# A change to a kernel

A Trainium2 kernel in Tile. Each change is traced through the code before it is run; then its result is given, and at the end why.

## The inputs

From the reference program:

~~~python
D_MODEL = 1024
BATCH = 1
SEQ = 256
DEPTH = 1
N_META = 16
EPS = 1e-6
BLOCK = 128
D_RNN = D_MODEL
RG_BLOCKS = 8
RG_BS = D_RNN // RG_BLOCKS
CONV_W = 4
RG_C = 8.0
MLA_HEADS = 16
Q_LORA = 384
KV_LORA = 256
QK_NOPE = 64
QK_ROPE = 32
V_DIM = 64
ROPE_BASE = 10000.0
PEER_HEADS = 8
PEER_NKEYS = 128
PEER_EXPERTS = PEER_NKEYS * PEER_NKEYS
PEER_QDIM = 256
PEER_TOPK = 16
IN_SIZES = (D_RNN, D_RNN, Q_LORA, KV_LORA, QK_ROPE, D_MODEL, D_MODEL)
IN_SPLITS = tuple(int(s) for s in np.cumsum(IN_SIZES)[:-1])
D_IN = int(sum(IN_SIZES))
DEPTH_2 = 2
N_A_LAYERS = DEPTH_2 // 2
N_B_LAYERS = DEPTH_2 - N_A_LAYERS
HEAD_DIM = 64
SB_HEADS = D_MODEL // HEAD_DIM
SWA_Q_HEADS = D_MODEL // HEAD_DIM
SWA_KV_HEADS = 4
SWA_GROUP = SWA_Q_HEADS // SWA_KV_HEADS
WINDOW = 128
Q_BLOCK = 128
D_FF = 2816
ROPE_THETA = 10000.0
RMS_EPS = 1e-6
FFN_RES_SCALE = 0.5
_drawn_inputs = setup_inputs
def setup_inputs(seed=0):
    out = dict(first_inputs(seed))
    for name, value in second_inputs(seed + 1).items():
        if name != "x":
            out[name + "_2"] = value
    return out
def setup_inputs(seed=0):
    import zlib
    import numpy as np
    out = dict(_drawn_inputs(seed))
    spreads = {}
    factors = {'norm1_g': 3.878,
     'rg_ba': 8.0,
     'rg_bx': 7.241,
     'q_norm_g': 7.607,
     'kv_norm_g': 7.747,
     'final_g': 4.714,
     'ffn1_norm_2': 4.788,
     'mix_norm_2': 3.901,
     'ffn2_norm_2': 5.967,
     'kv_norm_2': 8.0,
     'swa_sinks_2': 53.056,
     'final_norm_2': 8.289}
    for name, (base, spread) in spreads.items():
        noise = np.random.default_rng([zlib.crc32(name.encode()), seed]).standard_normal(out[name].shape)
        drawn = base * np.exp(spread * noise) if base else spread * noise
        out[name] = __import__('jax').numpy.asarray(drawn.astype(out[name].dtype))
    for name, factor in factors.items():
        out[name] = (out[name] * factor).astype(out[name].dtype)
    return out
~~~

## The kernel

This version passes the check below. Parts that the changes do not touch are left out, as marked.

~~~python
from contextlib import ExitStack
import numpy as np
import concourse.bass as bass
import concourse.tile as tile
from concourse import mybir
F32 = mybir.dt.float32
F32R = mybir.dt.float32r
U32 = mybir.dt.uint32
AF = mybir.ActivationFunctionType
OP = mybir.AluOpType
AX = mybir.AxisListType
PSUM = bass.MemoryType.PSUM
D = 1024
KB = 8
NM = 16
S = 256
T = NM + S
EPS = 1e-6
NEG = -1e30
HEADS = 16
# ... lines 21 to 32 stand in the diff
               ("kvn", 2), ("norm2", 8), ("f10", 8), ("mix0", 8), ("f20", 8), ("kvn2", 8), ("f11", 8),
               ("mix1", 8), ("f21", 8), ("tiny", 1)):
    PV[_n] = (_off, _w)
    _off += _w
# ... lines 37 to 43 stand in the diff
C1 = {}
_off = 0
for _n, _w in (("csq", 256), ("mask", T)):
    C1[_n] = (_off, _w)
    _off += _w
NC1 = _off
C2 = {}
_off = 0
for _n, _w in (("tri", 128), ("smask", 128), ("perm", 128), ("cos", 256), ("sin", 256), ("mask", 384)):
# ... lines 53 to 76 stand in the diff
    def g(self, n, k=None):
        o, w = PV[n]
        return self.pv[:, o:o + w] if k is None else self.pv[:, o + k:o + k + 1]
# ... lines 80 to 111 stand in the diff
        self.pump(i)
        self.ci += 1
# ... lines 114 to 120 stand in the diff
    def lin_b(self, ps, w, c0, xT, nk, n0, n1):
        self.lin_bs([(ps, w)], c0, xT, nk, n0, n1)
    def lin_bs(self, pairs, c0, xT, nk, n0, n1, ks=None):
        mm = self.nc.tensor.matmul
        xhi, xlo = xT
        for k in ks or range(nk):
            s = slice(c0 + k * 128, c0 + (k + 1) * 128)
            for ps, (whi, wlo) in pairs:
                mm(ps, whi[:, s], xhi[:, k, n0:n1], start=(k == 0), stop=False)
                mm(ps, whi[:, s], xlo[:, k, n0:n1], start=False, stop=False)
                mm(ps, wlo[:, s], xhi[:, k, n0:n1], start=False, stop=(k == nk - 1))
    def row_a(self, acc, w, xT, k, first, last):
        mm = self.nc.tensor.matmul
        whi, wlo = w
        xhi, xlo = xT
        for tb in range(2):
            t = slice(tb * 128, (tb + 1) * 128)
            for h in range(2):
                mm(acc[tb * 2 + h], xhi[:, k, t], whi[:, h * 512:(h + 1) * 512], start=first, stop=False)
            for h in range(2):
                mm(acc[tb * 2 + h], xhi[:, k, t], wlo[:, h * 512:(h + 1) * 512], start=False, stop=False)
            for h in range(2):
                mm(acc[tb * 2 + h], xlo[:, k, t], whi[:, h * 512:(h + 1) * 512], start=False, stop=last)
    def acc4(self):
        return [self.ps.tile([128, 512], F32, name="acc", tag="acc") for _ in range(4)]
    def bank(self, n=512, p=128):
        t = self.ps.tile([128, 512], F32, name="b", tag="b")
        return t[:p, :n]
    def split(self, hi, lo, src, scale=None):
        nc = self.nc
        if scale is None:
            nc.scalar.activation(hi, src, AF.Copy)
            nc.vector.tensor_sub(out=lo, in0=src, in1=hi.bitcast(F32))
        else:
            nc.scalar.activation(hi, src, AF.Identity, scale=scale)
            nc.vector.scalar_tensor_tensor(lo, src, scale, hi.bitcast(F32), op0=OP.mult, op1=OP.subtract)
    def tail(self, acc, rows):
        mm = self.nc.tensor.matmul
        n = len(rows)
        for i in range(4):
            t = slice((i // 2) * 128, (i // 2) * 128 + 128)
            c = slice((i % 2) * 512, (i % 2) * 512 + 512)
            for j, ((whi, wlo), (xhi, xlo), k) in enumerate(rows):
                mm(acc[i], xhi[:, k, t], whi[:, c], start=False, stop=False)
                mm(acc[i], xhi[:, k, t], wlo[:, c], start=False, stop=False)
                mm(acc[i], xlo[:, k, t], whi[:, c], start=False, stop=j == n - 1)
    def rstd(self, r, a, b, p=128):
        nc = self.nc
        nc.gpsimd.tensor_scalar(r, a, b, EPS, op0=OP.add, op1=OP.add)
        nc.gpsimd.tensor_tensor(out=r, in0=r, in1=self.c("half")[:p, 0:1], op=OP.pow)
    def diag(self, pool, r, tb):
        d = pool.tile([128, 128], F32, name=f"dg{tb}", bufs=1)
        self.nc.vector.tensor_scalar(d, self.ident, r, None, op0=OP.mult)
        return d
    def residual(self, pool, h, acc, scale, final=None, ahead=False):
# ... lines 176 to 181 left out
        dg = []
        for tb in range(2):
            q, t, r1, r12 = (r[:, 2 * i + tb:2 * i + tb + 1] for i in range(4))
            for i in (2 * tb, 2 * tb + 1):
# ... lines 186 to 191 left out
                if final:
                    hg, g = final
                    nc.vector.tensor_mul(out=hg[i], in0=h[:, tb, s], in1=g[i % 2])
                    nc.scalar.activation(acc[i], hg[i], AF.Square, scale=1.0 / 32, accum_out=s2[:, i:i + 1])
                if i == 2:
                    self.losplits(self.li)
                    dg.append(self.diag(pool, r[:, 6:7], 0))
            a, b = slice(2 * tb, 2 * tb + 1), slice(2 * tb + 1, 2 * tb + 2)
            if final:
                nc.gpsimd.tensor_scalar(q, ss[:, a], ss[:, b], EPS, op0=OP.add, op1=OP.add)
                nc.gpsimd.tensor_add(out=t, in0=s2[:, a], in1=s2[:, b])
                nc.gpsimd.tensor_scalar(t, q, EPS, t, op0=OP.mult, op1=OP.add)
                nc.gpsimd.tensor_tensor(out=r12, in0=t, in1=self.c("half")[:, 0:1], op=OP.pow)
            else:
                self.rstd(r12, ss[:, a], ss[:, b])
        dg.append(self.diag(pool, r[:, 7:8], 1))
        if ahead:
            self.pump(self.ci, 1)
            self.losplits(self.ci + 1)
        return dg, r
    def to_T(self, outs, x, dg, by_k=False):
        nc = self.nc
        bk = [self.ps.tile([128, 512], F32, name=n, tag=n) for n in ("b", "b", "acc", "acc", "acc", "acc")]
        p = [bk[k][:, :S] if k < 6 else bk[k - 2][:, S:2 * S] for k in range(KB)]
        order = [(tb, k) for tb in range(2) for k in range(KB)]
        for tb, k in sorted(order, key=lambda o: o[::-1]) if by_k else order:
            xb = x[2 * tb + k // 4][:, (k % 4) * 128:(k % 4 + 1) * 128]
            nc.tensor.matmul(p[k][:, tb * 128:tb * 128 + 128], xb, dg[tb], start=True, stop=True)
        def out(hi, lo, gain):
            for k in range(KB):
                self.split(hi[:, k, :], lo[:, k, :], p[k], gain[:, k:k + 1])
        (hi, lo), gain = outs[0]
        out(hi, lo, gain)
# ... lines 225 to 228 left out
    def bcast(self, dst, src, n):
        self.nc.scalar.dma_start(out=dst, in_=bass.AP(tensor=src.tensor, offset=src.offset, ap=[[0, 128], [1, n]]))
    def plan_block1(self):
        A, p = self.A, self.plan
        for i in range(22):
            p.append(A["w_in"][i])
        for i in range(2):
            p.append(A["w_v"][i])
        for i in range(8):
            p.append(A["w_qk"][i])
            p.append(A["w_in"][22 + 2 * i])
            p.append(A["w_in"][23 + 2 * i])
        for n in ("w_attn_out", "w_rnn_out"):
            for i in range(8):
                p.append(A[n][i])
        for k in range(8):
            p.append(A["w_out"][k * 128:(k + 1) * 128, :])
    def block1(self, h, spool):
        nc, tc, A = self.nc, self.tc, self.A
        mm = nc.tensor.matmul
        with ExitStack() as ctx:
# ... lines 250 to 255 stand in the diff
            def T1(name, shape, dt=F32):
                n = shape[0] * shape[1]
                t = big.tile([128, KB * T], dt, name=name, tag="t8")[:, :n]
                return t.rearrange("p (a b) -> p a b", b=shape[1])
            def W1(n=T):
# ... lines 261 to 263 left out
            nc.sync.dma_start(out=self.cst, in_=A["cst"])
# ... lines 265 to 267 left out
            self.prefetch(-2)
            c1 = one.tile([128, NC1], F32, name="c1")
# ... lines 270 to 274 left out
            self.prefetch(0)
# ... lines 276 to 285 left out
            hs = self.halves(h)
            def sums(i, x, acc, dve):
                c = sq[:x.shape[0], i // 2, (i % 2) * 512:(i % 2) * 512 + 512]
                if dve:
                    nc.vector.scalar_tensor_tensor(c, x, 1.0 / 1024, x, op0=OP.mult, op1=OP.mult, accum_out=acc)
                else:
                    nc.scalar.activation(c, x, AF.Square, scale=1.0 / 32, accum_out=acc)
            for i in range(2):
                sums(i, hm[:, i * 512:i * 512 + 512], ss[:16, 4 + i:5 + i], i)
            self.rstd(rm, ss[:16, 4:5], ss[:16, 5:6], 16)
            nc.vector.tensor_scalar(dm, self.ident[:16, :16], rm, None, op0=OP.mult)
            pm = self.bank(128)
            for k in range(KB):
                mm(pm[:, k * 16:k * 16 + 16], hm[:, k * 128:k * 128 + 128], dm, start=True, stop=True)
            for i in range(4):
                sums(i, hs[i], ss[:, i:i + 1], i % 2)
                if i % 2:
                    self.rstd(r[:, i // 2:i // 2 + 1], ss[:, i - 1:i], ss[:, i:i + 1])
            dg = [self.diag(sm, r[:, tb:tb + 1], tb) for tb in range(2)]
            n1m = W1(128).rearrange("p (a b) -> p a b", b=16)
            nc.vector.tensor_tensor(out=n1m, in0=pm.rearrange("p (a b) -> p a b", b=16),
                                    in1=g1[:, :, None].to_broadcast([128, KB, 16]), op=OP.mult)
# ... lines 308 to 316 left out
            CB = ((ckv, 2, 256, T, self.g("kvn"), ckvT, ((0, 128), (128, 128), (256, 16))),
# ... lines 318 to 334 left out
                nc.gpsimd.tensor_tensor(out=cs, in0=cs, in1=self.c("half")[:, 0:1].to_broadcast([128, 5]), op=OP.pow)
# ... lines 336 to 344 left out
            def cnorm2mm(ds):
                ps = []
# ... lines 347 to 353 left out
            def cnorm3(i, p):
                src, nb, n, width, gain, dst, tbs = CB[i]
# ... lines 356 to 361 left out
            def cnorm4(i, ys):
                hi, lo = CB[i][5]
# ... lines 364 to 396 left out
            for c in range(KB):
# ... lines 398 to 405 left out
                elif c == 3:
                    cp = cnorm2mm(ds)
# ... lines 408 to 431 left out
            for hf in range(2):
                whi, wlo = self.chunk()
# ... lines 434 to 475 left out
            def rnn_scan(c):
                u = W1()
                nc.gpsimd.tensor_mul(out=u, in0=rr[:, c, :], in1=iy[:, c, :])
                hs = W1()
# ... lines 480 to 483 left out
            st = {}
# ... lines 485 to 495 left out
                p = self.ps.tile([128, 512], F32, name="acc", tag="acc")[:, :T]
# ... lines 497 to 505 left out
                p = self.ps.tile([128, 512], F32, name="acc", tag="acc")
# ... lines 507 to 537 left out
            def pv(hh):
# ... lines 539 to 541 left out
                if hh % 2 == 0:
                    st["o"] = self.ps.tile([128, 512], F32, name="acc", tag="acc")
# ... lines 544 to 580 left out
            ya = [self.ps.tile([128, 512], F32, name="acc", tag="acc")[:, :S] for _ in range(2)]
            ya = list(zip(ya, self.chunks(2)))
# ... lines 583 to 591 left out
            for c in range(KB):
                if c < 2:
                    p = ya[c][0]
                else:
                    p = self.bank(S)
                    self.lin_b(p, self.chunk(), 0, oT, KB, 0, S)
# ... lines 598 to 601 left out
                self.split(hrT[0][:, c, :], hrT[1][:, c, :], gel[:, c, :])
                nc.vector.tensor_mul(out=sg[1][:, c, :], in0=p, in1=sg[1][:, c, :])
            mT = (T8("mhi", F32R, S), T8("mlo", F32R, S))
            for c in range(KB):
                p = self.bank(S)
                self.lin_b(p, self.chunk(), 0, hrT, KB, 0, S)
# ... lines 608 to 610 left out
                self.split(mT[0][:, c, :], mT[1][:, c, :], t)
            acc = self.acc4()
            for k in range(KB - 3):
                self.row_a(acc, self.chunk(), mT, k, k == 0, False)
            self.tail(acc, [(w, mT, KB - 3 + i) for i, w in enumerate(self.chunks(3))])
            return self.residual(spool, h, acc, 1.0, ahead=True)[0]
# ... lines 617 to 623 stand in the diff
            p.append(A["peer_wq"][2 * hd + 1])
# ... lines 625 to 631 stand in the diff
            p.append(V[b * 128:(b + 1) * 128, :])
# ... lines 633 to 662 stand in the diff
                if hd == 0:
                    self.lin_bs(list(zip(ps, self.chunks(2))), 0, x2T, KB, 0, S)
# ... lines 665 to 674 stand in the diff
                        c = tb * 256 + j * 128
                        mm(p[:, c:c + 128], qs[j][:, tb * 128:(tb + 1) * 128], keys[:, j, :], start=True, stop=True)
                nc.scalar.activation(s.rearrange("p a b -> p (a b)"), p, AF.Copy)
                units += [unit(hd, s, (0,)), unit(hd, s, (1,))] if hd == 0 else [unit(hd, s, (0, 1))]
            def top16(vals, idx, src, scr):
                nc.vector.max(out=vals[:, 0:8], in_=src)
                nc.vector.max_index(out=idx[:, 0:8], in_max=vals[:, 0:8], in_values=src)
                nc.vector.match_replace(out=scr, in_to_replace=vals[:, 0:8], in_values=src, imm_value=-3e38)
                yield
# ... lines 684 to 756 stand in the diff
                    if cur[0] is None:
                        if not units:
                            return
                        cur[0] = units.pop(0)
                    if next(cur[0], "end") == "end":
                        cur[0] = None
            u, owed = 0, 0.0
            for hd in range(8):
                query(hd, units)
                owed += 2 * PACE
                for _ in range(QB):
                    ublock(u)
                    u += 1
# ... lines 770 to 776 stand in the diff
                topk_step(int(owed))
# ... lines 778 to 813 stand in the diff
            rows = []
            for i, w in enumerate(self.chunks(3)):
# ... lines 816 to 822 stand in the diff
            hs = self.halves(h)
            for tb in range(2):
                q, r1 = r[:, tb:tb + 1], r[:, 4 + tb:5 + tb]
                nc.gpsimd.tensor_tensor(out=r1, in0=q, in1=self.c("half")[:, 0:1], op=OP.pow)
                for i in (2 * tb, 2 * tb + 1):
                    nc.gpsimd.tensor_scalar(hs[i], hg[i], r1, 1.0, op0=OP.mult, op1=OP.mult)
            return xT
    def plan_ffn(self, l, f):
        A, p = self.A, self.plan
        wi, wo = A[f"ffn{f}_in"][l], A[f"ffn{f}_out"][l]
        for j in range(NF):
            p.append(wi[2 * j])
            p.append(wi[2 * j + 1])
            if 2 <= j < NF - 1:
                p.append(wo[(j - 2) * 128:(j - 1) * 128, :])
        for j in range(NF - 3, NF):
            p.append(wo[j * 128:(j + 1) * 128, :])
    def plan_block2(self):
        A, p = self.A, self.plan
        self.b2 = len(p)
        self.plan_ffn(0, 1)
        for k in range(8):
            p.append(A["sb_v"][k])
        for c in range(8):
            p.append(A["sb_qk"][c])
            p.append(A["sb_qk"][8 + c])
        for k in range(8):
            p.append(A["sb_o"][k * 128:(k + 1) * 128, :])
        self.plan_ffn(0, 2)
        for i in range(2):
            p.append(A["kv_k"][i])
        for i in range(2):
            p.append(A["kv_v"][i])
        self.plan_ffn(1, 1)
        for i in range(8):
            p.append(A["swa_q"][i])
        for k in range(8):
            p.append(A["swa_o"][k])
        self.plan_ffn(1, 2)
    def xT(self, pool, tag="x"):
        return tuple(pool.tile([128, KB, S], F32R, name=tag + n) for n in ("hi", "lo"))
    def ffn(self, sm, h, xT):
        nc = self.nc
        acc = None
        hT = {}
        for j in range(NF):
            pg, pu = self.bank(S), self.bank(S)
            if j == 0:
                self.lin_bs(list(zip((pg, pu), self.chunks(2))), 0, xT, KB, 0, S)
            else:
                self.lin_b(pg, self.chunk(), 0, xT, KB, 0, S)
                self.lin_b(pu, self.chunk(), 0, xT, KB, 0, S)
# ... lines 875 to 877 left out
            hi = sm.tile([128, 1, S], F32R, name="fhi", bufs=4)
            lo = sm.tile([128, 1, S], F32R, name="flo", bufs=4)
# ... lines 880 to 888 left out
        acc = self.acc4()
# ... lines 890 to 894 left out
    def stick(self, pool, sm, xT, cc):
        nc = self.nc
        mm = nc.tensor.matmul
        v = pool.tile([128, 2, D], F32, name="sbv")
        oT = self.xT(pool, "o")
        acc = self.acc4()
# ... lines 901 to 908 left out
        NG = 4
        qk, Z, E, LB = {}, {}, {}, {}
        def X(c):
# ... lines 912 to 922 left out
                p = self.ps.tile([128, 512], F32, name="acc", tag="acc")[:, :384]
# ... lines 924 to 999 left out
    def shared_kv(self, sm, xT, cc, kT, v, more):
        nc = self.nc
        mm = nc.tensor.matmul
        ts = []
        ps = [self.bank(S), self.bank(S)]
# ... lines 1005 to 1010 left out
        ps = [self.bank(S), self.bank(S)]
        for i in range(2):
            whi, wlo = self.chunk()
# ... lines 1014 to 1021 left out
        for tb in range(2):
# ... lines 1023 to 1025 left out
    def swa(self, pool, sm, xT, cc, kT, v, sinks):
        nc = self.nc
        mm = nc.tensor.matmul
        oT = self.xT(pool, "o")
        st = {}
        RNG = ((0, 0, 128), (1, 128, 384))
        def X(*cs):
            ps = [self.bank(S) for _ in cs]
            ws = self.chunks(2) if len(cs) == 2 else [self.chunk()]
            self.lin_bs(list(zip(ps, ws)), 0, xT, KB, 0, S)
            for c, p in zip(cs, ps):
                st["t", c] = sm.tile([128, S], F32, name="rt")
# ... lines 1038 to 1051 left out
        def score(i):
            c, half = divmod(i, 2)
# ... lines 1054 to 1073 left out
        def weights(i):
# ... lines 1075 to 1077 left out
            for j, c0, c1 in RNG:
                nc.vector.tensor_scalar(s[:, c0:c1], s[:, c0:c1], mx[:, 4 + j:5 + j], None, op0=OP.mult)
        def transp(i):
            s, mx = st.pop(("s", i))
            p = self.bank(384)
            for j in range(3):
                nc.tensor.transpose(p[:, j * 128:(j + 1) * 128], s[:, j * 128:(j + 1) * 128], self.ident)
            pt = sm.tile([128, 384], F32, name="e", bufs=12)
            nc.scalar.activation(pt, p, AF.Copy)
            st["p", i] = pt
        def pv(c):
            tag = "acc" if c < KB - 3 else "b"
            po = self.ps.tile([128, 512], F32, name=tag, tag=tag)
            for half in range(2):
                grp = 2 * (c // 4) + half
                pt = st.pop(("p", 2 * c + half))
                vc = slice(grp * 64, grp * 64 + 64)
                o = po[half * 64:half * 64 + 64, :S]
                mm(o, v[:, 0, vc], pt[:, 0:256], start=True, stop=False)
                mm(o[:, 128:256], v[:, 1, vc], pt[:, 256:384], start=False, stop=True)
            self.split(oT[0][:, c, :], oT[1][:, c, :], po[:, :S])
        rows = self.out_proj(oT)
        FILL = {KB - 1: (1, 1), KB: (1, 1), KB + 1: (1, 0)}
        for c in range(KB + 3):
# ... lines 1102 to 1106 left out
            if c == 0:
                X(0, 1)
            elif c + 1 < KB:
                X(c + 1)
# ... lines 1111 to 1116 left out
            for _ in range(before):
# ... lines 1118 to 1124 left out
            for _ in range(after):
                next(rows)
            if c < KB:
                R1(c)
        return next(rows)
    def block2(self, h, out, xT):
# ... lines 1131 to 1142 stand in the diff
            nc.gpsimd.dma_start(out=c2, in_=A["c2"])
            cc = {n: c2[:, o:o + w] for n, (o, w) in C2.items()}
            sinks = one.tile([128, HEADS], F32, name="sinks")
            self.bcast(sinks, A["sinks"], HEADS)
            kT = one.tile([128, 2, S], F32, name="swk")
            v = one.tile([128, 2, 256], F32, name="swv")
            def norm(acc, scale, *gains):
                dg, _ = self.residual(sm, h, acc, scale)
                outs = [(self.xT((self.xs, pool)[i], "xo"[i]), self.g(g)) for i, g in enumerate(gains)]
                more = self.to_T(outs, self.halves(h), dg)
# ... lines 1153 to 1164 left out
            self.bcast(gain, A["final_norm"], D)
# ... lines 1166 to 1168 left out
            for i in range(4):
                tb, s = i // 2, slice((i % 2) * 512, (i % 2) * 512 + 512)
                nc.vector.scalar_tensor_tensor(h[:, tb, s], acc[i], 0.5, h[:, tb, s], op0=OP.mult, op1=OP.add)
                nc.scalar.activation(acc[i], h[:, tb, s], AF.Square, scale=1.0 / 32, accum_out=ss[:, i:i + 1])
                nc.vector.tensor_mul(out=hg[:, tb, s], in0=h[:, tb, s], in1=gain[:, s])
# ... lines 1174 to 1177 left out
                nc.scalar.activation(hg[:, tb, :512], hg[:, tb, :512], AF.Copy, scale=r)
                nc.sync.dma_start(out=out[tb * 128:(tb + 1) * 128, :512], in_=hg[:, tb, :512])
                nc.vector.tensor_scalar(hg[:, tb, 512:], hg[:, tb, 512:], r, None, op0=OP.mult)
                nc.scalar.dma_start(out=out[tb * 128:(tb + 1) * 128, 512:], in_=hg[:, tb, 512:])
def build(ctx, tc, A):
    net = Net(ctx, tc, A)
    net.plan_block1()
    net.plan_peer()
    net.plan_block2()
    ctx.enter_context(tc.manual_schedule())
# ... lines 1188 to 1198 stand in the diff
    return np.ascontiguousarray(w.reshape(k // 128, 128, n // 128, 128).transpose(2, 1, 0, 3).reshape(n // 128, 128, k))
def _cols(v):
    return np.asarray(v).reshape(-1, 128).T
def layouts(I):
    f = np.float32
    I = {k: np.asarray(v) for k, v in I.items()}
# ... lines 1205 to 1223 left out
    L["keys1"], L["keys2"] = (np.ascontiguousarray(I[n][0].T) for n in ("peer_keys1", "peer_keys2"))
    L["peer_u"] = np.ascontiguousarray(I["peer_u"][0].reshape(128, 128, 8, 128).transpose(0, 3, 2, 1).reshape(128, 128, 1024))
    L["peer_v"] = I["peer_v"][0]
    for n in (1, 2):
        wi = I[f"ffn{n}_w_in_2"]
        L[f"ffn{n}_in"] = np.stack([_blk(np.stack([w[:, :FF].reshape(D, NF, 128), w[:, FF:].reshape(D, NF, 128)], 2)
# ... lines 1230 to 1238 left out
    order = np.array([(2 * (c // 4) + half) * 4 + c % 4 for c in range(8) for half in range(2)])
    L["swa_q"] = _blk(I["swa_w_q_2"][0].reshape(D, 16, 64)[:, order].reshape(D, D))
    L["swa_o"] = np.ascontiguousarray(I["swa_w_o_2"][0].reshape(16, 64, D)[order].reshape(8, 128, D))
    L["final_g"], L["final_norm"], L["sinks"] = I["final_g"], I["final_norm_2"], I["swa_sinks_2"].reshape(-1)
    pv = dict(norm1=I["norm1_g"], convw=I["conv_w"], convb=I["conv_b"], ba=I["rg_ba"], bx=I["rg_bx"],
              lam=I["rg_lambda"], qn=I["q_norm_g"], kvn=I["kv_norm_g"], norm2=I["norm2_g"],
              f10=I["ffn1_norm_2"][0], mix0=I["mix_norm_2"][0], f20=I["ffn2_norm_2"][0], kvn2=I["kv_norm_2"],
              f11=I["ffn1_norm_2"][1], mix1=I["mix_norm_2"][1], f21=I["ffn2_norm_2"][1])
# ... lines 1247 to 1254 stand in the diff
    cos, sin = np.cos(ang), np.sin(ang)
    cos2, sin2 = np.concatenate([cos, cos]), np.concatenate([-sin, sin])
    zz = np.zeros((64, T), f)
    causal = np.where(i[None, :] <= i[:, None], f(0), f(NEG))
    c1 = dict(csq=np.concatenate([np.ones((64, S), f), cos2[:, NM:], sin2[:, NM:]]),
              mask=np.concatenate([np.zeros((128, 144), f), causal], 1))
    L["krot"] = np.concatenate([np.concatenate([zz, cos2, cos2]), np.concatenate([zz, sin2, sin2])], 1)
    L["c1"] = np.ascontiguousarray(np.concatenate([c1[n] for n in C1], 1))
    inv = np.power(f(10000.0), -np.arange(32, dtype=f) / f(32))
    ang = np.arange(S, dtype=f)[None, :] * inv[:, None]
    cos, sin = np.cos(ang), np.sin(ang)
    perm = np.zeros((128, 128), f)
    perm[i, (i // 64) * 64 + (i % 64 + 32) % 64] = 1
    c2 = dict(tri=(i[:, None] > i[None, :]).astype(f), smask=(i[:, None] < i[None, :]).astype(f), perm=perm,
# ... lines 1269 to 1272 left out
def kernel(**inputs):
    import concourse.bacc as bacc
    from concourse.bass_utils import run_bass_kernel_spmd
    arrays = layouts(inputs)
    nc = bacc.Bacc("TRN2", target_bir_lowering=False, num_devices=1)
    A = {n: nc.dram_tensor(n, a.shape, mybir.dt.from_np(a.dtype), kind="ExternalInput").ap() for n, a in arrays.items()}
    A["G"] = nc.dram_tensor("coef", (128 * 128 * S, 1), F32, kind="Internal").ap()
    A["out"] = nc.dram_tensor("out", (S, D), F32, kind="ExternalOutput").ap()
    with tile.TileContext(nc) as tc:
        with ExitStack() as ctx:
            build(ctx, tc, A)
    r = run_bass_kernel_spmd(nc, [arrays], core_ids=[0])
    return r.results[0]["out"].reshape(1, S, D)
~~~

## The check

Each version is built for the chip and then run in the instruction-level simulator with its race detector on. The run must end, and the outputs must be finite and agree with the reference within bounds. A version can fail by a data race, a semaphore race, a deadlock, NaN or inf, wrong values, a read of memory that it has not written, or a refusal by the build. The simulator fills memory that was never written with NaN and refuses most reads of bytes that still belong to an earlier tile. Tile gives a tile its slot at its first write; tiles of one tag take their slots in the order in which the code first writes them, while other ready work may be reordered; a deadlock over slots is found when the kernel is built.

## Change 1, to the kernel above

~~~diff
--- before.py
+++ after.py
@@ -21,12 +21,13 @@
 FF = 2816
 NF = FF // 128
 EXP_BLOCKS = 128
-RING = 49
-PACE = 1.75
-QB = 7
+NU1 = 66
+NU2 = 28
+PACE = 1.7
+QB = 6
 BURST = 1.4
-NBURST = 16
-GB = 4
+NBURST = 14
+NG = S // 4
 PV = {}
 _off = 0
 for _n, _w in (("norm1", 8), ("convw", 32), ("convb", 8), ("ba", 8), ("bx", 8), ("lam", 8), ("qn", 3),
@@ -37,7 +38,7 @@
 NPV = _off
 CST = {}
 _off = 0
-for _n, _w in (("ident", 128), ("ones", 128), ("iota16", 16), ("tok", 2), ("half", 2)):
+for _n, _w in (("ident", 128), ("ones", 128), ("iota", 128), ("half", 2)):
     CST[_n] = (_off, _w)
     _off += _w
 NCST = _off
@@ -53,24 +54,41 @@
     C2[_n] = (_off, _w)
     _off += _w
 NC2 = _off
+class Slots:
+    def __init__(self):
+        self.all, self.occ, self.clock = [], {}, 0
+    def add(self, ap, until=1 << 30):
+        self.all.append([ap, until, self.clock])
+    def take(self, j):
+        free = [s for s in self.all if j < s[1] and not any(o is s for o in self.occ.values())]
+        if not free:
+            return None
+        s = min(free, key=lambda s: (s[1], s[2]))
+        self.occ[j] = s
+        return s[0]
+    def free(self, j):
+        self.clock += 1
+        self.occ.pop(j)[2] = self.clock
 class Net:
     def __init__(self, ctx, tc, A):
         self.tc, self.nc, self.A = tc, tc.nc, A
         self.base = ctx.enter_context(tc.tile_pool(name="base", bufs=1))
-        self.raws = ctx.enter_context(tc.tile_pool(name="raws", bufs=5))
-        self.his = ctx.enter_context(tc.tile_pool(name="his", bufs=4))
-        self.los = ctx.enter_context(tc.tile_pool(name="los", bufs=4))
         self.ps = ctx.enter_context(tc.tile_pool(name="ps", bufs=4, space=PSUM))
         self.plan, self.di, self.si, self.li, self.ci = [], 0, 0, 0, 0
         self.raw, self.hi, self.lo = {}, {}, {}
-        self.RA, self.SA, self.bufs, self.lim = 5, 3, 4, None
-        self.pools = [(self.his, self.los)]
+        self.rs, self.hs, self.ls = Slots(), Slots(), Slots()
+        self.places(self.base, 2, 4, 4)
+        self.RA, self.SA, self.done = 6, 3, 0
         self.b2 = 1 << 30
-        self.side = []
         self.cst = self.base.tile([128, NCST], F32, name="cst")
         self.pv = self.base.tile([128, NPV], F32, name="pv")
         self.ident = self.c("ident")
         self.ones = self.c("ones")
+    def places(self, pool, nr, nh, nl, until=1 << 30):
+        for n, k, sl in (("raw", nr, self.rs), ("whi", nh, self.hs), ("wlo", nl, self.ls)):
+            for i in range(k):
+                dt = F32 if n == "raw" else F32R
+                sl.add(pool.tile([128, 1024], dt, name=f"{n}{i}", bufs=1), until)
     def c(self, n):
         o, w = CST[n]
         return self.cst[:, o:o + w]
@@ -80,32 +98,45 @@
     def pump(self, i, ahead=None):
         nc = self.nc
         ahead = self.SA if ahead is None else ahead
+        while self.done < min(i, self.ci):
+            self.hs.free(self.done)
+            self.ls.free(self.done)
+            self.done += 1
         self.prefetch(i)
-        lim = len(self.plan) if self.lim is None else self.lim
         self.losplits(max(i, self.si - 1))
-        while self.si < min(i + ahead + 1, lim, self.di):
+        while self.si < min(i + ahead + 1, self.di):
             j = self.si
             self.losplits(j - 1)
-            hp, lp = self.pools[0 if j < self.b2 or (j - self.b2) % 6 < 4 else 1]
-            self.hi[j] = hp.tile([128, 1024], F32R, name="whi")
-            self.lo[j] = lp.tile([128, 1024], F32R, name="wlo")
-            nc.scalar.activation(self.hi[j], self.raw[j], AF.Copy)
+            t = self.hs.take(j)
+            if t is None:
+                assert j > i
+                break
+            self.hi[j] = t
+            nc.scalar.activation(t, self.raw[j], AF.Copy)
             self.si += 1
             if j <= i:
                 self.losplits(j)
+        self.prefetch(i)
     def prefetch(self, i):
         nc = self.nc
         while self.di < min(i + self.RA, len(self.plan)):
             j = self.di
-            self.raw[j] = self.raws.tile([128, 1024], F32, name="raw")
-            nc.sync.dma_start(out=self.raw[j], in_=self.plan[j])
+            t = self.rs.take(j)
+            if t is None:
+                break
+            self.raw[j] = t
+            nc.sync.dma_start(out=t, in_=self.plan[j])
             self.di += 1
-            if self.side and j >= 10:
-                self.side.pop(0)()
     def losplits(self, n):
         while self.li <= n and self.li < self.si:
             j = self.li
-            self.nc.vector.tensor_sub(out=self.lo[j], in0=self.raw.pop(j), in1=self.hi[j].bitcast(F32))
+            t = self.ls.take(j)
+            if t is None:
+                assert j > self.ci
+                break
+            self.lo[j] = t
+            self.nc.vector.tensor_sub(out=t, in0=self.raw.pop(j), in1=self.hi[j].bitcast(F32))
+            self.rs.free(j)
             self.li += 1
     def chunk(self):
         i = self.ci
@@ -114,7 +145,7 @@
         return self.hi.pop(i), self.lo.pop(i)
     def chunks(self, n):
         i = self.ci
-        self.pump(i, self.bufs - 1)
+        self.pump(i, 5)
         self.losplits(i + n - 1)
         self.ci += n
         return [(self.hi.pop(j), self.lo.pop(j)) for j in range(i, i + n)]
@@ -250,6 +281,7 @@
             one = ctx.enter_context(tc.tile_pool(name="b1one", bufs=1))
             big = ctx.enter_context(tc.tile_pool(name="b1big", bufs=10))
             sm = ctx.enter_context(tc.tile_pool(name="b1sm", bufs=2))
+            self.places(one, 3, 0, 0, self.p1)
             def T8(name, dt=F32, n=T):
                 t = big.tile([128, KB, T], dt, name=name, tag="t8")
                 return t if n == T else t[:, :, :n]
@@ -617,7 +649,7 @@
     def plan_peer(self):
         A, p = self.A, self.plan
         V = A["peer_v"]
-        self.vplan = []
+        self.p1 = len(p)
         u = 0
         for hd in range(8):
             p.append(A["peer_wq"][2 * hd])
@@ -625,7 +657,7 @@
             for _ in range(QB):
                 p.append(A["peer_u"][u])
                 u += 1
-        while u < 2 * RING:
+        while u < NU1 + NU2:
             p.append(A["peer_u"][u])
             u += 1
         for b in range(EXP_BLOCKS):
@@ -633,30 +665,48 @@
             if u < EXP_BLOCKS:
                 p.append(A["peer_u"][u])
                 u += 1
-    def zero_g(self, pool):
-        nc = self.nc
-        z = pool.tile([128, 512], F32, name="zeros")
-        nc.gpsimd.memset(z, 0.0)
-        gv = self.A["G"].rearrange("(a p f) o -> a p (f o)", p=128, f=512)
-        for a in range(64):
-            self.side.append(lambda a=a: nc.sync.dma_start(out=gv[a], in_=z))
     def peer(self, h, dg, spool):
         nc, tc, A = self.nc, self.tc, self.A
         mm = nc.tensor.matmul
-        G = A["G"]
         with ExitStack() as ctx:
             one = ctx.enter_context(tc.tile_pool(name="p1", bufs=1))
-            sm = ctx.enter_context(tc.tile_pool(name="psm", bufs=2))
-            acts = ctx.enter_context(tc.tile_pool(name="pact", bufs=RING))
-            tk = ctx.enter_context(tc.tile_pool(name="ptk", bufs=1))
+            wctx = ctx.enter_context(ExitStack())
+            ring = one.tile([128, EXP_BLOCKS, S], F32, name="ring")
+            work = wctx.enter_context(tc.tile_pool(name="p2", bufs=1)).tile([128, 2560], F32, name="work")
+            top = ring[:, 112:, :].rearrange("p a b -> p (a b)")
+            used = [0, 0]
+            def carve(shape, dt=F32, src=0):
+                n = int(np.prod(shape))
+                t = (top, work)[src][:, used[src]:used[src] + n]
+                used[src] += n
+                assert used[src] <= (4096, 2560)[src]
+                t = t if dt == F32 else t.bitcast(dt)
+                names = "abcde"[:len(shape)]
+                return t.rearrange(f"p ({' '.join(names)}) -> p {' '.join(names)}", **dict(zip(names, shape)))
             x2T = self.xT(self.xs)
             self.to_T([(x2T, self.g("norm2"))], self.halves(h), dg)
-            keys = one.tile([128, 2, 128], F32, name="keys")
-            nc.scalar.dma_start(out=keys[:, 0, :], in_=A["keys1"])
-            nc.scalar.dma_start(out=keys[:, 1, :], in_=A["keys2"])
-            spacer = one.tile([1, 1], F32, name="spacer")
-            io16 = self.c("iota16")
-            scat = []
+            hd_ = A["G"][0:128 * 2048, :].rearrange("(p f) o -> p (f o)", f=2048)
+            h_ = h.rearrange("p a b -> p (a b)")
+            nc.gpsimd.dma_start(out=hd_, in_=h_)
+            back = self.b2 - 12
+            self.rs.add(h[:, 0, :], back)
+            for b in (100, 104, 108):
+                self.rs.add(ring[:, b:b + 4, :].rearrange("p a b -> p (a b)"), self.p1 + 16 + NU1)
+            keys = carve((2, 128))
+            nc.gpsimd.dma_start(out=keys[:, 0, :], in_=A["keys1"])
+            nc.gpsimd.dma_start(out=keys[:, 1, :], in_=A["keys2"])
+            iota = self.c("iota")
+            io16 = iota[:, :16]
+            res = carve((3, 2, 128))
+            qt = [carve((S,)) for _ in range(3)]
+            sct = [carve((2, 256)) for _ in range(2)]
+            t12, i12f, pqf = (carve((2, 2, 16)) for _ in range(3))
+            i12, pq = (carve((2, 2, 16), U32) for _ in range(2))
+            scr = carve((256,), F32, 1)
+            cand = carve((16, 16), F32, 1)
+            sel = carve((2, 16), U32, 1)
+            sums = carve((16,), F32, 1)
+            oh = carve((2, 2, 16, 16), F32, 1)
             def query(hd, units):
                 qs = []
                 ps = [self.bank(S), self.bank(S)]
@@ -665,10 +715,10 @@
                 for p in ps:
                     if hd:
                         self.lin_b(p, self.chunk(), 0, x2T, KB, 0, S)
-                    q = sm.tile([128, S], F32, name="q", bufs=3)
-                    nc.scalar.activation(q, p, AF.Copy)
-                    qs.append(q)
-                s = sm.tile([128, 2, 256], F32, name="sc", bufs=2)
+                    qt.append(qt.pop(0))
+                    nc.scalar.activation(qt[-1], p, AF.Copy)
+                    qs.append(qt[-1])
+                s = sct[hd % 2]
                 p = self.bank(512)
                 for tb in range(2):
                     for j in range(2):
@@ -684,73 +734,52 @@
                 nc.vector.max(out=vals[:, 8:16], in_=scr)
                 nc.vector.max_index(out=idx[:, 8:16], in_max=vals[:, 8:16], in_values=scr)
                 yield
+            late = []
             def unit(hd, s, tbs):
-                t12 = tk.tile([128, 2, 2, 16], F32, name="t12")
-                i12 = tk.tile([128, 2, 2, 16], U32, name="i12")
-                i12f = tk.tile([128, 2, 2, 16], F32, name="i12f")
-                scr = tk.tile([128, 256], F32, name="scr")
-                ts = tk.tile([128, 2, 16], F32, name="ts")
-                sel = tk.tile([128, 2, 16], U32, name="sel")
+                hk = slice(hd * 16, hd * 16 + 16)
                 for tb in tbs:
                     for j in range(2):
                         yield from top16(t12[:, tb, j, :], i12[:, tb, j, :], s[:, tb, j * 128:(j + 1) * 128], scr[:, :128])
-                    cand = tk.tile([128, 16, 16], F32, name="cand")
                     nc.vector.tensor_add(out=cand, in0=t12[:, tb, 0, :, None].to_broadcast([128, 16, 16]),
                                          in1=t12[:, tb, 1, None, :].to_broadcast([128, 16, 16]))
                     yield
-                    yield from top16(ts[:, tb, :], sel[:, tb, :], cand.rearrange("p a b -> p (a b)"), scr)
-                gg = sm.tile([128, 2, 16], F32, name="gg", bufs=3)
-                t = slice(tbs[0], tbs[-1] + 1)
-                n = len(tbs)
-                nc.vector.tensor_sub(out=gg[:, t], in0=ts[:, t], in1=ts[:, t, 0:1].to_broadcast([128, n, 16]))
-                nc.scalar.activation(gg[:, t], gg[:, t], AF.Exp)
-                nc.vector.tensor_copy(out=i12f[:, t], in_=i12[:, t])
-                pqf = tk.tile([128, 2, 2, 16], F32, name="pqf")
-                pq = tk.tile([128, 2, 2, 16], U32, name="pq")
-                nc.vector.tensor_scalar(pq[:, t, 0, :], sel[:, t], 4, None, op0=OP.logical_shift_right)
-                nc.vector.tensor_scalar(pq[:, t, 1, :], sel[:, t], 15, None, op0=OP.bitwise_and)
-                nc.vector.tensor_copy(out=pqf[:, t], in_=pq[:, t])
-                yield
-                ex = tk.tile([128, 2, 2, 16], F32, name="ex")
-                for tb in tbs:
+                    yield from top16(res[:, 2, tb, hk], sel[:, tb, :], cand.rearrange("p a b -> p (a b)"), scr)
+                    while late:
+                        late.pop(0)()
+                    nc.vector.tensor_copy(out=i12f[:, tb], in_=i12[:, tb])
+                    nc.vector.tensor_scalar(pq[:, tb, 0, :], sel[:, tb], 4, None, op0=OP.logical_shift_right)
+                    nc.vector.tensor_scalar(pq[:, tb, 1, :], sel[:, tb], 15, None, op0=OP.bitwise_and)
+                    nc.vector.tensor_copy(out=pqf[:, tb], in_=pq[:, tb])
+                    nc.vector.tensor_tensor(out=oh[:, tb].rearrange("p j a b -> p (j a) b"),
+                                            in0=pqf[:, tb].rearrange("p j a -> p (j a)")[:, :, None].to_broadcast([128, 32, 16]),
+                                            in1=io16[:, None, :].to_broadcast([128, 32, 16]), op=OP.is_equal)
                     for j in range(2):
-                        oh = tk.tile([128, 16, 16], F32, name="oh")
-                        nc.vector.tensor_tensor(out=oh, in0=pqf[:, tb, j, :, None].to_broadcast([128, 16, 16]),
-                                                in1=io16[:, None, :].to_broadcast([128, 16, 16]), op=OP.is_equal)
-                        nc.vector.tensor_mul(out=oh, in0=oh, in1=i12f[:, tb, j, None, :].to_broadcast([128, 16, 16]))
-                        nc.vector.tensor_reduce(out=ex[:, tb, j, :], in_=oh, axis=AX.X, op=OP.add)
-                        yield
-                sums = tk.tile([128, 2], F32, name="sums")
-                nc.vector.tensor_reduce(out=sums[:, t], in_=gg[:, t], axis=AX.X, op=OP.add)
-                nc.vector.reciprocal(sums[:, t], sums[:, t])
-                nc.vector.tensor_mul(out=gg[:, t], in0=gg[:, t], in1=sums[:, t, None].to_broadcast([128, n, 16]))
-                ad = sm.tile([128, 2, 16], U32, name="ad", bufs=3)
-                for tb in tbs:
-                    nc.vector.tensor_scalar(ex[:, tb, 1, :], ex[:, tb, 1, :], float(S), self.c("tok")[:, tb:tb + 1],
-                                            op0=OP.mult, op1=OP.add)
-                    nc.vector.scalar_tensor_tensor(ad[:, tb, :], ex[:, tb, 0, :], float(128 * S), ex[:, tb, 1, :],
-                                                   op0=OP.mult, op1=OP.add)
-                for tb in tbs:
-                    for j in range(16):
-                        nc.gpsimd.memset(spacer, 0.0)
-                        x = nc.gpsimd.indirect_dma_start(
-                            out=G, out_offset=bass.IndirectOffsetOnAxis(ap=ad[:, tb, j:j + 1], axis=0),
-                            in_=gg[:, tb, j:j + 1], in_offset=None, compute_op=OP.add)
-                        for (h0, t0, x0) in scat:
-                            if t0 != tb or h0 == hd:
-                                tc.declare_no_dep(x.ins, x0.ins, reason="other cells: another token or expert")
-                        scat.append((hd, tb, x))
-                yield
-            act = {}
+                        nc.gpsimd.tensor_mul(out=oh[:, tb, j], in0=oh[:, tb, j],
+                                             in1=i12f[:, tb, j, None, :].to_broadcast([128, 16, 16]))
+                    late.append(lambda tb=tb: nc.vector.tensor_reduce(out=res[:, 0:2, tb, hk], in_=oh[:, tb], axis=AX.X,
+                                                                      op=OP.add))
+                    yield
+            pair = {}
+            built = [0]
             def ublock(b):
-                if b % 2 == 0:
-                    act["p"] = self.ps.tile([128, 512], F32, name="b", tag="b")
-                p = act["p"]
-                self.lin_b(p[:, (b % 2) * S:(b % 2 + 1) * S], self.chunk(), 0, x2T, KB, 0, S)
-                if b % 2 == 1:
-                    t = acts.tile([128, 512], F32, name="act")
-                    nc.scalar.activation(t, p, AF.Gelu_apprx_tanh)
-                    act[b // 2] = t
+                n = 4 * built[0]
+                if b < NU1 + 2:
+                    if b % 2 == 0:
+                        pair["p"] = self.ps.tile([128, 512], F32, name="b", tag="b")
+                    p = pair["p"]
+                    self.lin_b(p[:, (b % 2) * S:(b % 2 + 1) * S], self.chunk(), 0, x2T, KB, 0, S)
+                    if b % 2 == 1:
+                        nc.scalar.activation(ring[:, b - 1:b + 1, :].rearrange("p a b -> p (a b)"), p,
+                                             AF.Gelu_apprx_tanh)
+                    return
+                p = self.bank(S)
+                self.lin_b(p, self.chunk(), 0, x2T, KB, 0, S)
+                if n:
+                    nc.scalar.activation(p[:, :n], p[:, :n], AF.Gelu_apprx_tanh)
+                if n < S:
+                    nc.scalar.activation(ring[:, b, n:], p[:, n:], AF.Gelu_apprx_tanh)
+                if n:
+                    nc.vector.tensor_mul(out=ring[:, b, :n], in0=p[:, :n], in1=ring[:, b, :n])
             units, cur = [], [None]
             def topk_step(n):
                 for _ in range(n):
@@ -770,7 +799,7 @@
                     owed += PACE * (BURST if u < NBURST else 1)
                     topk_step(int(owed))
                     owed -= int(owed)
-            while u < 2 * RING:
+            while u < NU1:
                 ublock(u)
                 u += 1
                 owed += PACE
@@ -778,36 +807,85 @@
                 owed -= int(owed)
             while units or cur[0] is not None:
                 topk_step(1)
-            Gv = G.rearrange("(n p t) o -> p n (t o)", p=128, t=S)
-            gt = {}
-            def gload(i):
-                if i * GB < EXP_BLOCKS:
-                    gt[i] = sm.tile([128, GB, S], F32, name="gt", bufs=2)
-                    nc.gpsimd.dma_start(out=gt[i], in_=Gv[:, i * GB:(i + 1) * GB, :])
-            gload(0)
-            gload(1)
+            gg = res[:, 2].rearrange("p t (h k) -> p (t h) k", k=16)
+            nc.vector.tensor_sub(out=gg[:, :, 1:], in0=gg[:, :, 1:], in1=gg[:, :, 0:1].to_broadcast([128, 16, 15]))
+            nc.vector.memset(gg[:, :, 0:1], 0.0)
+            nc.scalar.activation(gg, gg, AF.Exp)
+            while late:
+                late.pop(0)()
+            nc.vector.tensor_reduce(out=sums, in_=gg, axis=AX.X, op=OP.add)
+            nc.vector.reciprocal(sums, sums)
+            nc.vector.tensor_mul(out=gg, in0=gg, in1=sums[:, :, None].to_broadcast([128, 16, 16]))
+            ublock(u)
+            ublock(u + 1)
+            u += 2
+            rT = h[:, 1, :768].rearrange("p (a b) -> p a b", b=S)
+            for c0, n in ((0, 2), (2, 1)):
+                p = self.ps.tile([128, 512], F32, name="acc", tag="acc")
+                for i in range(2 * n):
+                    nc.tensor.transpose(p[:, i * 128:(i + 1) * 128], res[:, c0 + i // 2, i % 2, :], self.ident)
+                nc.scalar.activation(rT[:, c0:c0 + n, :].rearrange("p a b -> p (a b)"), p[:, :n * S], AF.Copy)
+            used[1] = 0
+            et = [carve((4, 128), F32, 1) for _ in range(3)]
+            at = [carve((4, 128), F32, 1) for _ in range(2)]
+            st = {}
+            def onehots(g):
+                if g >= NG:
+                    return
+                t0 = 4 * g
+                e, a = et[g % 3], at[g % 2]
+                for i in range(4):
+                    nc.gpsimd.tensor_scalar(e[:, i, :], iota, rT[:, 1, t0 + i:t0 + i + 1], None, op0=OP.is_equal)
+                for i in range(4):
+                    nc.vector.tensor_scalar(a[:, i, :], iota, rT[:, 0, t0 + i:t0 + i + 1], rT[:, 2, t0 + i:t0 + i + 1],
+                                            op0=OP.is_equal, op1=OP.mult)
+                st[g] = (e, a)
+            def group(g, nb):
+                t0 = 4 * g
+                e, a = st.pop(g)
+                p = self.ps.tile([128, 512], F32, name="acc", tag="acc")
+                for i in range(4):
+                    mm(p[:, i * 128:(i + 1) * 128], e[:, i, :], a[:, i, :], start=True, stop=True)
+                pg = p.rearrange("p (t b) -> p b t", b=128)
+                onehots(g + 1)
+                nc.vector.tensor_mul(out=ring[:, :nb, t0:t0 + 4], in0=pg[:, :nb, :], in1=ring[:, :nb, t0:t0 + 4])
+                nc.scalar.activation(ring[:, nb:, t0:t0 + 4], pg[:, nb:, :], AF.Copy)
+                built[0] = g + 1
+            onehots(0)
+            g = 0
+            for i in range(2, NU2):
+                ublock(u)
+                u += 1
+                while g * (NU2 - 2) < NG * (i - 1):
+                    group(g, u)
+                    g += 1
+            self.rs.add(h[:, 1, :], back)
+            wctx.close()
             acc = self.acc4()
             cT = {}
+            cp = ctx.enter_context(tc.tile_pool(name="p3", bufs=2))
             def coef(b2):
-                b = 2 * b2
-                if b % GB == 0:
-                    gload(b // GB + 2)
-                c = act.pop(b2)
-                nc.vector.tensor_mul(out=c, in0=c, in1=gt[b // GB][:, b % GB:b % GB + 2, :].rearrange("p a b -> p (a b)"))
-                hi = sm.tile([128, 2, S], F32R, name="chi", bufs=2)
-                lo = sm.tile([128, 2, S], F32R, name="clo", bufs=2)
-                self.split(hi.rearrange("p a b -> p (a b)"), lo.rearrange("p a b -> p (a b)"), c)
-                cT[b2] = (hi, lo)
+                hi, lo = cT[b2] = cp.tile([128, 2, S], F32R, name="chi"), cp.tile([128, 2, S], F32R, name="clo")
+                self.split(hi.rearrange("p a b -> p (a b)"), lo.rearrange("p a b -> p (a b)"),
+                           ring[:, 2 * b2:2 * b2 + 2, :].rearrange("p a b -> p (a b)"))
+            def room(b, n=4):
+                return ring[:, b:b + n, :].rearrange("p a b -> p (a b)")
             coef(0)
-            gain = []
             for b in range(EXP_BLOCKS - 3):
+                if b == 32:
+                    self.rs.add(room(0), self.b2)
+                    self.rs.add(room(4), self.b2)
                 if b == EXP_BLOCKS // 2:
+                    gain = [room(16, 2), room(18, 2)]
                     for i in range(2):
-                        gain.append(acts.tile([128, 512], F32, name="act"))
-                        self.bcast(gain[i], A["final_g"][i * 512:i * 512 + 512], 512)
+                        src = A["final_g"][i * 512:i * 512 + 512]
+                        nc.gpsimd.dma_start(out=gain[i], in_=bass.AP(tensor=src.tensor, offset=src.offset,
+                                                                     ap=[[0, 128], [1, 512]]))
                 if b % 2 == 0 and b // 2 + 1 < EXP_BLOCKS // 2:
                     coef(b // 2 + 1)
                 self.row_a(acc, self.chunk(), cT[b // 2], b % 2, b == 0, False)
+                if self.ci == back + 1:
+                    nc.gpsimd.dma_start(out=h_, in_=hd_)
                 if u < EXP_BLOCKS:
                     ublock(u)
                     u += 1
@@ -816,7 +894,7 @@
                 b = EXP_BLOCKS - 3 + i
                 rows.append((w, cT[b // 2], b % 2))
             self.tail(acc, rows)
-            hg = [acts.tile([128, 512], F32, name="act") for _ in range(4)]
+            hg = [room(20 + 2 * i, 2) for i in range(4)]
             dg, r = self.residual(spool, h, acc, 1.0, (hg, gain), ahead=True)
             xT = self.xT(self.xs)
             self.to_T([(xT, self.g("f10"))], hg, dg)
@@ -1131,12 +1209,10 @@
         nc, tc, A = self.nc, self.tc, self.A
         with ExitStack() as ctx:
             one = ctx.enter_context(tc.tile_pool(name="q1", bufs=1))
-            his2 = ctx.enter_context(tc.tile_pool(name="his2", bufs=2))
-            los2 = ctx.enter_context(tc.tile_pool(name="los2", bufs=2))
             pool = ctx.enter_context(tc.tile_pool(name="q2", bufs=1))
             sm = ctx.enter_context(tc.tile_pool(name="q3", bufs=2))
-            self.pools.append((his2, los2))
-            self.SA, self.bufs, self.lim = 4, 6, None
+            self.places(one, 3, 2, 2)
+            self.SA = 4
             hg = one.tile([128, 2, D], F32, name="hg")
             gain = one.tile([128, D], F32, name="gain")
             c2 = one.tile([128, NC2], F32, name="c2")
@@ -1188,11 +1264,8 @@
     hh = ctx.enter_context(tc.tile_pool(name="hres", bufs=1))
     h = hh.tile([128, 2, D], F32, name="h")
     sp = ctx.enter_context(tc.tile_pool(name="stats", bufs=2))
-    with tc.tile_pool(name="z", bufs=1) as zp:
-        net.zero_g(zp)
-        dg = net.block1(h, sp)
+    dg = net.block1(h, sp)
     net.xs = ctx.enter_context(tc.tile_pool(name="xs", bufs=1))
-    net.lim = net.b2 + 4
     net.block2(h, A["out"], net.peer(h, dg, sp))
 def _blk(w):
     k, n = w.shape
@@ -1247,8 +1320,8 @@
     pv["tiny"] = np.full((128,), 1e-34, f)
     L["pv"] = np.ascontiguousarray(np.concatenate([_cols(pv[n]) for n in PV], 1))
     i = np.arange(128)
-    cst = dict(ident=np.eye(128, dtype=f), ones=np.ones((128, 128), f), iota16=np.tile(np.arange(16, dtype=f), (128, 1)),
-               tok=np.stack([i, i + 128], 1).astype(f), half=np.full((128, 2), -0.5, f))
+    cst = dict(ident=np.eye(128, dtype=f), ones=np.ones((128, 128), f), iota=np.tile(np.arange(128, dtype=f), (128, 1)),
+               half=np.full((128, 2), -0.5, f))
     L["cst"] = np.ascontiguousarray(np.concatenate([cst[n] for n in CST], 1))
     inv = np.power(f(10000.0), -np.arange(16, dtype=f) * f(2.0 / 32))
     ang = np.arange(T, dtype=f)[None, :] * inv[:, None]
~~~

### Trace

1. The hunks, in order.
 - Constants: `RING`/`GB` go; `NU1=66`, `NU2=28`, `PACE=1.7`, `QB=6`, `NBURST=14`, `NG=64` come.
 - `CST`: `iota16` and `tok` become a 128-wide `iota`.
 - `Slots`, `places`, `pump`, `prefetch`, `losplits`, `chunks`: hand-managed slots over fixed tiles replace the pools `raws`/`his`/`los`.
 - Block 1: three extra raw slots, valid until `self.p1`.
 - `plan_peer`: 66+28 u blocks precede the V rows. `zero_g` goes.
 - `peer`: one `ring` [128,128,256], carved scratch, h saved to `G`, scores in `sct`, delayed reduces, one-hot matmuls for the gates, raw slots inside `ring` and `h`.
 - Block 2: `places(one, 3, 2, 2)`. `build` and the host constants follow.

2. Space in peer, bytes per partition. Base: 10 slots × 4096 = 40960; cst 386×4 = 1544; pv 142×4 = 568. h 8192, xs 2×8192 = 16384, ring 131072, work 2560×4 = 10240. That is 208960. Two `diag` tiles of 512 in the stats pool give 209984, plus a few narrow statistics whose lines are left out. The Trainium skill's SBUF page leaves about 208 KiB = 212992, so about 3000 bytes remain. Later p3 (2×2×2048 = 8192) replaces work (10240). Blocks 1 and 2 have 13 and 17 chunk tiles, as before.

3. Carved sizes. Top: keys 256, res 768, qt 768, sct 1024, three fp32 tiles 192, two U32 tiles 128: 3136 ≤ 4096. Work: 256+256+32+16+1024 = 1584; afterwards 5×512 = 2560, exactly the assert's limit.

4. Are hi and lo slots freed before their matmuls are written? `pump(i)` frees `done < min(i, self.ci)`. A chunk is freed at the next `chunk()`, after its `lin_b` or `row_a` was emitted. The overwrite is a later write to the same tile, which Tile orders behind the matmul reads. Closed.

5. Can an assert fire? With 4 lo slots and chunks before ci freed, the first refused lo is ci+4, so `j > self.ci` holds. With 4 hi slots (block 1 and `peer`), `chunks(3)` at i fills hi i..i+3; hi i+4 is refused with j > i. In `residual`, `losplits(self.li)` has li = si = i+4 at most, or a slot is still free. Before it, with `ahead`, `pump(self.ci, 0)` frees three. No assert.

6. Raw slots at the boundaries. For j ≥ p1 only two base slots accept until `peer` adds h[:,0] and ring 100, 104, 108. Ring raws hold j < p1+16+66 = p1+82, whose last chunk is `ublock(65)`. The first write to ring 100..111 is `group(0, 69)`, later. h raws hold j < b2-12; rooms 0 and 4 hold j < b2, consumed by the tail. At `chunks(3)`, i = b2-3, two rooms plus two base slots carry the three needed raws. Closed.

7. h saved and restored. `nc.gpsimd.dma_start(out=hd_, in_=h_)` writes the first 262144 cells of `G`, inside 4194304. The first raw into h is a later write, ordered behind that DMA and the `to_T` reads. The restore triggers at `self.ci == back + 1`; V row 116 is chunk b2-12, so ci hits b2-11 exactly once there, as the u blocks ended at b = 33. All h raws (j < back) are split by then. DMA queue order does not order a read after a write, per the Trainium skill's DMA page; the dependency through `G` gives a semaphore wait. The residual adds into h after that.

8. Does `s = sct[hd % 2]` get overwritten before its unit has read it? No pool protects it, so count. One tb takes 4+1+2+1 = 8 yields. Head 0 has two units of 9 calls, the others 17 calls. The last read of s in unit k falls at cumulative step 12+17k (top16 j=1, first half, of tb=1). Steps given after m heads: 13.6m, plus 0.68 for each of u = 1..13.
 - m=1: 17.68, against 18 available, so none is lost.
 - m=2: 35.36, against 35 available; unit 0 needs 12.
 - m=3: 49; unit 1 needs 29.
 - m=4: 63, needs 46. m=5: 76, needs 63.
 - m=6: 90, needs 80. m=7: 104; unit 5 needs 97.
 Query(7) writes sct[1] seven steps after unit 5's last read. Closed, with little room. The total is 137, against 117+30 given before the draining loop.

9. Delayed reduces. `late` is emptied before the next write of `i12f` and `oh`, and once more before the transposes. `hk` belongs to its own generator and `tb` is a default argument. The rank-1 entry is the maximum, so `gg` minus it with a zero in place 0 gives the softmax input; `sums` is [128,16] for (t h).

10. Gate layout. Transposes put slots on partitions and tokens on the free axis: rT[:,0]=row, 1=column, 2=gate. `e.T @ a` gives partition = column, free = row b, which matches `ring[:, b, t]`; slots sum, so repeated experts add. Four single start/stop matmuls at 128-column offsets fill one bank. GpSimd makes `e` from SBUF only; ring products read PSUM on Vector, as the engine rules allow.

11. Which ring cells get a gate, once each? i=2: ublock(68) with n=0, then g=0,1,2 (0, 26, 52 < 64) with nb=69: multiply 0..68, copy into 69..127. ublock(69) has n=12: gelu on p[:, :12], product with the stored gates, plain gelu for 12..255. Later groups multiply those tokens. i=27: g*26 < 64*26 ends at 64 groups, u=94. From ublock(94), n=256 and everything is a product. `ring[:, :nb, ...]` reads only written blocks: 0..67 come from pairs.

12. The copies cover 112..127, where res and scores lay; res was already transposed into h, and a write behind those reads is ordered. h[:,1] becomes a raw slot after the last onehot reads it. Old work bytes pass to p3 after the release.

13. The end. Room 0..7 is given at b=32, after coef(16) was issued at b=30. Gains take blocks 16..19 at b=64, hg takes 20..27 after the tail. `cT` uses two slots; coef(b2+2) comes after the rows of b2. No stale use appears.

14. PSUM: acc tiles of `group` are read before the fourth next one; `acc4` follows the groups, and `bank` keeps four. Every wait points to an earlier instruction, so no cycle shows.

15. Forecast: no fault found. The riskiest access is the unprotected reuse of `sct`, closed by the count that `owed += PACE * (BURST if u < NBURST else 1)` gives: 104 against 97. The remaining doubt is space and lines left out. The version is expected to pass.

Verdict before the run: it passes the check (chance of passing: 80 in 100).

### Result

The version passed the check. It also gave the right result on a Trainium2 chip.

## Why change 1 passed

A near version read memory that it had not written, or went out of bounds:

~~~text
RuntimeError: Attempt to read data for sbuf tensor ring_3057 (id: 199) accessed memory that's potentially conflicting with
  - mhi_2642 (line 286, 
~~~

From that version to this one:

~~~diff
--- before.py
+++ after.py
@@ -764,5 +764,5 @@
             def ublock(b):
                 n = 4 * built[0]
-                if not n:
+                if b < NU1 + 2:
                     if b % 2 == 0:
                         pair["p"] = self.ps.tile([128, 512], F32, name="b", tag="b")
@@ -775,8 +775,10 @@
                 p = self.bank(S)
                 self.lin_b(p, self.chunk(), 0, x2T, KB, 0, S)
-                nc.scalar.activation(p[:, :n], p[:, :n], AF.Gelu_apprx_tanh)
+                if n:
+                    nc.scalar.activation(p[:, :n], p[:, :n], AF.Gelu_apprx_tanh)
                 if n < S:
                     nc.scalar.activation(ring[:, b, n:], p[:, n:], AF.Gelu_apprx_tanh)
-                nc.vector.tensor_mul(out=ring[:, b, :n], in0=p[:, :n], in1=ring[:, b, :n])
+                if n:
+                    nc.vector.tensor_mul(out=ring[:, b, :n], in0=p[:, :n], in1=ring[:, b, :n])
             units, cur = [], [None]
             def topk_step(n):
~~~

The riskiest place is the hand-over in `ublock` from paired to single expert blocks, at block 68. `NU1 + 2` is 68, so blocks 0 to 67 run as pairs, and a pair reaches `ring` only under `if b % 2 == 1`.

The loop `for i in range(2, NU2)` then calls `ublock(68)` while `built[0]` is still 0, followed by `group(0, 69)`. That group reads `ring[:, :nb, t0:t0 + 4]`, block 68 included. The test `if b < NU1 + 2:` sends block 68 down the single path. With n = 0, `if n < S:` writes all 256 tokens, and `if n:` skips the empty slices.

In the near version, `if not n:` made block 68 the even half of a pair. It got a PSUM tile and matmuls but no `ring` write. Three groups then ran, so `ublock(69)` saw n = 12 and took the single path, and block 68 never received its gelu values; only the groups' own products, which read it first, wrote there. The message names `ring` against `mhi`, a block 1 tile. The reading instruction is likely the product in `group`.

The deciding rule comes from the check: the simulator refuses most reads of bytes that still belong to an earlier tile. The ordering of the writes comes from the code. The same garbage on a chip was not run.

The trace in hindsight. The forecast was right. Step 11 decided it: it has `ublock(68)` run with n = 0 before `group(0, 69)`. Its closing words, "0..67 come from pairs", leave out who writes block 68. The writer is the `if n < S:` activation, so this risk was closed only in part, and step 15 ranked `sct` above it.

Step 8 says "against 117+30 given before the draining loop". The pace gives 117.64 + 30.6 = 148.24, so 148 steps against 137 needed. The 104 against 97 for `sct` recounts correctly.

Step 2 left open "a few narrow statistics whose lines are left out", with about 3000 bytes remaining. The build and the chip run settle that the version fits.

To carry over. When blocks written in pairs hand over to blocks written singly, take the first block after the switch and name the line that writes it before the first read whose range includes it. Check the parity of a pair that could be left half done.
